# A change to a kernel

A Trainium2 kernel in raw Bass. Each change is traced through the code before it is run; then its result is given, and at the end why.

## The inputs

From the reference program:

~~~python
D_MODEL = 1024
BATCH = 1
SEQ = 256
DEPTH = 2
PLE_DIM = 256
HEAD_DIM = 64
SB_WIDTH = D_MODEL // 4
SB_HEADS = SB_WIDTH // HEAD_DIM
MLA_WIDTH = D_MODEL // 2
MLA_HEADS = MLA_WIDTH // HEAD_DIM
MLA_NOPE_DIM = 64
MLA_ROPE_DIM = 32
MLA_V_DIM = HEAD_DIM
MLA_Q_RANK = 384
MLA_KV_RANK = 256
CONV_WIDTH = D_MODEL // 4
CONV_K = 3
MIX_WIDTH = SB_WIDTH + MLA_WIDTH + CONV_WIDTH
IN_SIZES = (SB_WIDTH, SB_WIDTH, SB_WIDTH,
            MLA_Q_RANK, MLA_KV_RANK, MLA_ROPE_DIM,
            CONV_WIDTH, CONV_WIDTH, CONV_WIDTH)
IN_WIDTH = sum(IN_SIZES)
D_FF = 2816
Q_BLOCK = 128
ROPE_BASE = 10000.0
EPS = 1e-6
NEG_INF = -1e30
GRID_W = 64
CTX_LEN = 256
N_MIXERS = 4
ROPE_THETA = 10000.0
NORM_EPS = 1e-6
NEG_INF_2 = -1e30
DA_HEADS = D_MODEL // (2 * HEAD_DIM)
DA_V_DIM = 2 * HEAD_DIM
SWA_HEADS = D_MODEL // HEAD_DIM
SWA_KV_HEADS = 4
SWA_WINDOW = 128
GA_HEADS = D_MODEL // HEAD_DIM
GA_KV_HEADS = 4
NA_HEADS = D_MODEL // HEAD_DIM
NA_ROWS = 8
NA_COLS = 16
N_GROUPS = 4
def setup_inputs(seed=0):
    out = dict(first_inputs(seed))
    for name, value in second_inputs(seed + 1).items():
        if name != "x":
            out[name + "_2"] = value
    return out
def setup_inputs(seed=0):
    import zlib
    import numpy as np
    out = dict(_drawn_inputs(seed))
    spreads = {}
    factors = {'g_mla_q': 6.288,
     'g_mla_kv': 4.125,
     'g_ffn2_post': 2.867,
     'g_ple_pre': 3.799,
     'mod_b_2': 4.044,
     'norm1_g_2': 8.0,
     'norm2_g_2': 8.0,
     'a_lam_2': 5.555,
     'a_subln_g_2': 8.0,
     'b_sink_2': 8.0,
     'moe_router_g_b_2': 8.0,
     'moe_router_e_b_2': 8.0,
     'final_g_2': 2.887}
    for name, (base, spread) in spreads.items():
        noise = np.random.default_rng([zlib.crc32(name.encode()), seed]).standard_normal(out[name].shape)
        drawn = base * np.exp(spread * noise) if base else spread * noise
        out[name] = jnp.asarray(drawn.astype(out[name].dtype))
    for name, factor in factors.items():
        out[name] = (out[name] * factor).astype(out[name].dtype)
    return out
~~~

## The kernel

This version passes the check below. Parts that the changes do not touch are left out, as marked.

~~~python
from contextlib import ExitStack
import numpy as np
import concourse.bass as bass
from concourse import mybir
F32 = mybir.dt.float32
I32 = mybir.dt.int32
ALU = mybir.AluOpType
ACT = mybir.ActivationFunctionType
AX = mybir.AxisListType.X
ENG = mybir.EngineType
P = 128
D = 1024
KT = D // P
S = 256
# ... lines 15 to 32 left out
    def up(self, *what):
        self.count[1] += self.each
        self.table[(self.name,) + what] = self.count[1]
        return self.sem, self.each
    def at(self, *what):
        return self.sem, self.known[(self.name,) + what] if self.known else 1
# ... lines 39 to 41 left out
    def last(self):
        return self.sem, self.n
# ... lines 44 to 46 left out
    "pe_project": "pr_tile pr_rot kv_block", "pe_values": "v_tile", "pe_attend": "sc_done tw_turned av_done", "pe_out": "o_turned out_tile",
# ... lines 48 to 114 left out
    at, where = 0, {}
# ... lines 116 to 121 left out
class Kernel:
# ... lines 123 to 130 left out
        self.ps = stack.enter_context(nc.psum_tensor("ps", [P, 8, BANK], F32))
# ... lines 132 to 151 left out
    def first_memory(self):
# ... lines 153 to 207 left out
        tmp = [t[:, 0, 0:P] for t in (self.cvb, self.cvc, self.cvh)]
# ... lines 209 to 221 left out
        at = self.offset
# ... lines 223 to 251 left out
        self.h2 = self.take(KT, 2 * S)
        self.Q, self.K, self.V = (self.take(KT, 2 * S) for _ in range(3))
# ... lines 254 to 258 left out
        self.pr2 = self.take(2, 2 * BANK)
        self.at = self.take(2, 4 * P)
# ... lines 261 to 282 left out
        at = (i * DEPTH + l) * KT
        return self.cols[:, at:at + KT]
    def gain_mla(self, l):
        at = P
        return self.cols[:, at + l * 3:at + l * 3 + 3], self.cols[:, at + 6 + l * 2:at + 6 + l * 2 + 2]
    def conv_w(self, l, i, j):
        at = P + 10 + (l * 3 + i) * 2 + j
        return self.cols[:, at:at + 1]
    def mod_col(self, l, which, k, s):
        at = l * 48 + which * 8 + k
# ... lines 293 to 302 left out
def act_setup(k):
    act, s, a = k.nc.scalar, k.s, k.a
    for i, (dst, parts) in enumerate(k.rows):
        r0 = 0
        for v in parts:
            act.dma_start(dst[r0:r0 + v.shape[0], :], v).then_inc(*s[f"rows{i}"].up())
# ... lines 309 to 336 left out
def pe_setup(k):
# ... lines 338 to 340 left out
    for i, (src, parts) in enumerate(k.rows):
        n = sum(v.shape[0] for v in parts)
        pe.wait_ge(s[f"rows{i}"].sem, 16 * len(parts))
        pe.transpose(k.ps[:, 4 + i, 0:n], src[0:n, :], k.c["ident"][0:n, 0:n]).then_inc(*s["cols_turned"].up(i))
# ... lines 345 to 353 left out
    V, s = k.nc.vector, k.s
# ... lines 355 to 367 left out
    V, s = k.nc.vector, k.s
# ... lines 369 to 372 left out
    V, s = k.nc.vector, k.s
# ... lines 374 to 381 left out
    V, s = k.nc.vector, k.s
# ... lines 383 to 390 left out
    V, s, t, R = k.nc.vector, k.s, k.rope_t, slice(0, P)
# ... lines 392 to 439 left out
        last = pe.matmul(k.ps[:, 0, 0:S], k.c["ones"], k.sq[:, t, :], start=(t == 0), stop=(t == 7))
    last.then_inc(*s["post_summed"].up(l, name))
def dve_post_norm(k, l, name, y, gain):
    V, s, r = k.nc.vector, k.s, k.rscale[:, 0:S]
# ... lines 444 to 463 left out
def act_prepare(k, l, name, gain, x_ready):
    act, s = k.nc.scalar, k.s
    for t in range(KT):
        act.wait_ge(*x_ready[t])
        act.activation(k.hu[:, t, :], k.X1[:, t, :], ACT.Copy, scale=gain[:, t:t + 1]).then_inc(*s["made"].up(l, name, t))
# ... lines 469 to 507 left out
    V, s, r = k.nc.vector, k.s, k.rscale[:, S:2 * S]
# ... lines 509 to 574 left out
def sp_latent_part(k, l, i):
    sp, s, a = k.nc.sync, k.s, k.a
    uq, ukv = (a[n].rearrange("l (k p) (h w) -> p (l k) h w", p=P, h=8) for n in ("w_mla_uq", "w_mla_ukv"))
    if i == 0:
        sp.wait_ge(*(s["mx_product"].at(l - 1, "y") if l else s["setup_turned"].at("ctx", 3)))
    w, n, at, width = ((uq, 3, 0, 64), (uq, 3, 64, 32), (ukv, 2, 0, 64), (ukv, 2, 64, 64))[i]
    dst = (k.uq, k.uq_turned, k.uk, k.uv)[i].rearrange("p t (h w) -> p t h w", h=8)
# ... lines 582 to 584 left out
def pe_ffn(k, l, f):
    pe, s, ps = k.nc.tensor, k.s, k.ps
# ... lines 587 to 589 left out
    def product(c, j):
        bank = chunk_bank(c, GU_BANK[j])
# ... lines 592 to 598 left out
        for t in range(HK):
            if c == 0 and j == "P1":
                pe.wait_ge(*s["made"].at(l, name, t))
# ... lines 602 to 611 left out
    def chunk(c):
# ... lines 613 to 633 left out
        if (l, f) == (0, 0) and 1 <= c <= 4:
            if c > 1:
                pe.wait_ge(*(s["setup_out_dve"] if c % 2 == 0 else s["setup_out_act"]).at("ctx", c - 2))
# ... lines 637 to 639 left out
        if mod is not None:
            if (l, f) == (0, 0):
                pe.wait_ge(*s["setup_out_act"].at("ctx", 3))
# ... lines 643 to 702 left out
        last = pe.matmul(k.ps[:, MOD_BANK, n:n + 1], k.sq[:, 0, n * P:(n + 1) * P], k.c["ones"][:, 0:1], start=True, stop=True, skip_group_check=True)
# ... lines 704 to 716 left out
def pe_modulate(k, l, m, slot, bank):
# ... lines 718 to 720 left out
    for t in (0, 2, 4, 6, 1, 3, 5, 7):
        g = t // 2
        last = pe.matmul(k.ps[32 * g:32 * g + 32, bank, :], k.cs[:, t, :], k.mslots[slot][:, t, :], start=(t % 2 == 0), stop=(t % 2 == 1),
                         tile_position=(0, 32 * g), skip_group_check=True)
# ... lines 725 to 729 left out
        last = pe.matmul(k.ps[:, bank, at + 2 * q:at + 2 * q + 2], row[:, q * P:(q + 1) * P], k.c["sel"], start=True, stop=True, skip_group_check=True)
    last.then_inc(*s["mod_turned"].up(l, m))
def dve_modulation_out(k, l, m, bank, at):
    V, s = k.nc.vector, k.s
# ... lines 734 to 737 left out
def act_ffn(k, l, f, gain, x_ready):
    act, s, ps = k.nc.scalar, k.s, k.ps
# ... lines 740 to 752 left out
    for t in range(KT):
        act.wait_ge(*x_ready[t])
        act.activation(k.hu[:, t, :], k.X1[:, t, :], ACT.Copy, scale=gain[:, t:t + 1]).then_inc(*s["made"].up(l, name, t))
# ... lines 756 to 812 left out
    V, s = k.nc.vector, k.s
# ... lines 814 to 818 left out
    V, s = k.nc.vector, k.s
# ... lines 820 to 827 left out
    V, s = k.nc.vector, k.s
# ... lines 829 to 850 left out
def dve_token_sums(k, l, f):
    V, s = k.nc.vector, k.s
    name, t_sum, hu = f"ffn{f}", s["t_sum"], k.hu
    T1, T2, T3, T4 = k.xt
    for t in (0, 2):
        V.wait_ge(*s["made"].at(l, name, t + 1))
        V.tensor_tensor(T1[:, t:t + 2, :], hu[:, t:t + 2, P:S], hu[:, t:t + 2, 0:P], ALU.subtract).then_inc(*t_sum.up(l, f, 1))
    V.wait_ge(*s["made"].at(l, name, KT - 1))
# ... lines 859 to 864 left out
    V, s, sq = k.nc.vector, k.s, k.sq
# ... lines 866 to 870 left out
def dve_ffn(k, l, f):
    V, s, ps = k.nc.vector, k.s, k.ps
# ... lines 873 to 887 left out
    def chunk(c):
# ... lines 889 to 937 left out
    for c in range(CHUNKS):
        chunk(c)
# ... lines 940 to 944 left out
    last = CHUNKS - 1
# ... lines 946 to 962 left out
    for n in (1, 0):
# ... lines 964 to 966 left out
        V.tensor_scalar(k.diag[:, n, :], k.c["ident"], k.rpost[:, n:n + 1], None, ALU.mult).then_inc(*s["y_diag"].up(l, f, n))
# ... lines 968 to 976 left out
    half, n = HALF_OF[name], IN_AT[name][1]
# ... lines 978 to 981 left out
    bank = SCORE_BANKS[g]
# ... lines 983 to 990 left out
        at, n = IN_AT[name]
        sp.dma_start(mixer_weight(k, name), win[:, l * KT:(l + 1) * KT, at:at + n]).then_inc(*s[f"arrive{HALF_OF[name]}"].up("in", l, name))
    def load_out(i):
        half = (2, 3, 0, 1)[i]
# ... lines 995 to 1025 left out
def pe_mixer(k, l):
    pe, s, c, ps, h = k.nc.tensor, k.s, k.c, k.ps, k.h
    done, on = s["mx_product"], s["mx_pe"]
    def product(name, j, dst, src):
        w = mixer_weight(k, name)
        for t in range(KT):
            last = pe.matmul(dst, w[:, t, j * P:(j + 1) * P], src[:, t, :], start=(t == 0), stop=(t == KT - 1), skip_group_check=True)
# ... lines 1033 to 1035 left out
    for t in range(KT):
        pe.wait_ge(*s["made"].at(l, "mix", t))
        for bank, name in enumerate(("q", "k")):
# ... lines 1039 to 1047 left out
        last = product("cq", j, k.banks(4, 2, S)[:, j, :], k.hu)
# ... lines 1049 to 1054 left out
    for t in (0, 2, 4, 6, 1, 3, 5, 7):
        r = slice(32 * (t // 2), 32 * (t // 2) + 32)
        last = pe.matmul(ps[r, 7, 0:S], w[:, t, 256:288], h[:, t, :], start=(t % 2 == 0), stop=(t % 2 == 1), tile_position=(0, 32 * (t // 2)), skip_group_check=True)
# ... lines 1058 to 1060 left out
        last = pe.matmul(ps[:, 5, 0:S], c["ones"], k.sq[:, t, :], start=(t == 0), stop=(t == 2), skip_group_check=True)
# ... lines 1062 to 1064 left out
    for hd in range(4):
        r = slice(64 * (hd % 2), 64 * (hd % 2) + 64)
        pe.matmul(ps[:, hd % 2, (hd // 2) * S:(hd // 2 + 1) * S], k.sbk[r, hd // 2, 0:P], k.sbq[r, hd // 2, :], start=True, stop=True, skip_group_check=True)
        last = pe.matmul(ps[:, 2 + hd % 2, (hd // 2) * P:(hd // 2 + 1) * P], k.sbk[r, hd // 2, P:S], k.sbq[r, hd // 2, P:S],
                         start=True, stop=True, skip_group_check=True)
# ... lines 1070 to 1072 left out
        last = pe.matmul(ps[:, 6, 0:S], c["ones"], k.sq[:, 3 + t, :], start=(t == 0), stop=(t == 1), skip_group_check=True)
# ... lines 1074 to 1104 left out
    for i, m in enumerate(("sum4", "rot_sum")):
        last = pe.matmul(ps[ROPE, TURN_BANKS[2], i * S:(i + 1) * S], c[m], k.kr, start=True, stop=True, tile_position=(0, 64), skip_group_check=True)
# ... lines 1107 to 1145 left out
    for hd in range(4):
        o = slice(64 * (hd % 2), 64 * (hd % 2) + 64)
        at = 2 * (hd % 2) + hd // 2
        pe.matmul(ps[o, 3, (hd // 2) * S:(hd // 2 + 1) * S], k.sbv[:, 0, hd * 64:(hd + 1) * 64], az[:, at, 0:S], start=(hd // 2 == 0), stop=False, skip_group_check=True)
        last = pe.matmul(ps[o, 3, (hd // 2) * S + P:(hd // 2 + 1) * S], k.sbv[:, 1, hd * 64:(hd + 1) * 64], az[:, at, S:S + P],
                         start=False, stop=True, skip_group_check=True)
    last.then_inc(*on.up(l, "sb_out"))
    for g in range(6):
        sc, _, _, h0, i = score_group(k, g)
        pe.wait_ge(*s["mx_dve"].at(l, "probs", g))
        for j in range(4):
            v = sc[:, j // 2, (j % 2) * P:(j % 2 + 1) * P] if i == 0 else sc[:, j, :]
            last = pe.transpose(ps[:, SCORE_BANKS[g], j * P:(j + 1) * P], v, c["ident"])
# ... lines 1159 to 1163 left out
    for hd in range(8):
        o = slice(64 * (hd % 2), 64 * (hd % 2) + 64)
        b, col = 2 + hd // 4, (hd // 2 % 2) * S
        pe.matmul(ps[o, b, col:col + S], k.v[:, 0, hd * 64:(hd + 1) * 64], k.pt[:, hd, 0:S], start=(hd // 2 % 2 == 0), stop=False, skip_group_check=True)
        last = pe.matmul(ps[o, b, col + P:col + S], k.v[:, 1, hd * 64:(hd + 1) * 64], k.pt[:, hd, S:S + P], start=False, stop=True, skip_group_check=True)
# ... lines 1169 to 1181 left out
def act_mixer(k, l):
    act, s, ps = k.nc.scalar, k.s, k.ps
    up, on = s["mx_act"], s["mx_pe"]
# ... lines 1185 to 1211 left out
    for dst, banks, name in ((k.qh, Q_BANKS, "qh"), (k.kh, K_BANKS, "kh")):
        act.wait_ge(*on.at(l, name, 1))
        for i in range(2):
            last = act.activation(every_other(dst, 1, i), k.banks(banks[1], 1, S)[64 * i:64 * i + 64, :, :], ACT.Copy)
# ... lines 1216 to 1242 left out
def dve_mixer(k, l):
    V, s, c, ps = k.nc.vector, k.s, k.c, k.ps
    up, on = s["mx_dve"], s["mx_pe"]
# ... lines 1246 to 1270 left out
    for dst, banks, name in ((k.qh, Q_BANKS, "qh"), (k.kh, K_BANKS, "kh")):
        V.wait_ge(*on.at(l, name, 0))
        for i in range(2):
            last = V.tensor_copy(every_other(dst, 0, i), k.banks(banks[0], 1, S)[64 * i:64 * i + 64, :, :])
# ... lines 1275 to 1282 left out
    for i in range(4):
        r = slice(32 * i, 32 * i + 32)
        last = V.tensor_tensor(k.qh[R, :, :].rearrange("p (r i) s -> p r i s", r=2)[:, :, i, :], t1[r, :, :], t2[r, :, :], ALU.add)
# ... lines 1286 to 1372 left out
def sp_query_weights(k, i):
    sp, s = k.nc.sync, k.s
    sp.dma_start(k.qweights[i], columns(k.a["a_w_qkv_2"][0], 512 * i)).then_inc(*s[f"slot{i}"].up("chunk", i))
def pe_ple(k, l):
    pe, s, ps = k.nc.tensor, k.s, k.ps
# ... lines 1378 to 1386 left out
    for t in range(KT):
        pe.wait_ge(*s["made"].at(l, "ple", t))
# ... lines 1389 to 1396 left out
    for t in range(2):
        for i in range(2):
            last = pe.transpose(ps[:, 2, i * S + t * P:i * S + (t + 1) * P], k.pin[:, t, i * P:(i + 1) * P], k.c["ident"])
# ... lines 1400 to 1432 left out
    V, s = k.nc.vector, k.s
# ... lines 1434 to 1470 left out
def act_context_shifts(k):
    act, s = k.nc.scalar, k.s
    for t in range(KT):
        H = k.h2[:, t, S:2 * S]
        act.wait_ge(*s["t_normed"].at("a0", t, 1))
        act.activation(H, H, ACT.Identity, bias=k.mod_col(0, 0, t, 1)).then_inc(*s["t_made"].up("a0", t, 1))
def pe_context_queries(k, tiles):
# ... lines 1478 to 1480 left out
    for j in tiles:
        if j % 4 == 0:
            pe.wait_ge(*s[f"slot{j // 4}"].at("chunk", j // 4))
        if j == 0:
            pe.wait_ge(*s["t_made"].at("a0", KT - 1, 1))
        pe.wait_ge(*free[j])
        for t in range(KT):
            last = pe.matmul(k.ps[:, CONTEXT_BANKS[j], 0:S], k.qweights[j // 4][:, t, j % 4 * P:(j % 4 + 1) * P], k.h2[:, t, S:2 * S],
# ... lines 1489 to 1497 left out
def sp_chunk(k, n, slot, src, *before):
# ... lines 1499 to 1502 left out
    dst = k.slots2[slot][:, 0:width].rearrange("p (a b) -> p a b", a=src.shape[1])
    sp.dma_start(dst, src).then_inc(*s[f"slot{slot}"].up("chunk", n))
def chunk_view(k, slot, width):
    return k.slots2[slot][:, 0:KT * width].rearrange("p (k f) -> p k f", k=KT)
def columns(w, at, n=512):
# ... lines 1508 to 1515 left out
def act_modulated(k, tag, which, l, streams):
# ... lines 1517 to 1521 left out
    for t in range(KT):
        for st in streams:
            H = k.h2[:, t, st * S:(st + 1) * S]
            act.wait_ge(*s["t_normed"].at(tag, t, st))
            act.activation(H, H, ACT.Identity, bias=k.mod_col(l, which, t, st)).then_inc(*s["t_made"].up(tag, t, st))
def dve_modulated(k, tag, which, l, streams):
    V, s = k.nc.vector, k.s
# ... lines 1529 to 1531 left out
        at = l * 48 + which * 8 + 8
# ... lines 1533 to 1538 left out
    for t in range(KT):
        for st in streams:
            c = slice(st * S, (st + 1) * S)
            V.scalar_tensor_tensor(k.h2[:, t, c], k.x[:, t, c], k.lnA[:, st, t:t + 1], r[:, c], ALU.mult, ALU.mult).then_inc(*s["t_normed"].up(tag, t, st))
def pe_project(k, tag, first, slots, ntok, tiles, dup=False, made=None, behind=None):
    pe, s = k.nc.tensor, k.s
    def rotate(j):
        pe.wait_ge(*s["pr_copied"].at(tag, j))
        if j >= 2:
            pe.wait_ge(*s["pr_sin"].at(tag, j - 2))
        elif behind:
            pe.wait_ge(*s["pr_sin"].at(behind, 6 + j))
        pe.matmul(k.ps[:, 4 + j % 2, 0:S], k.c["rotx"], k.pr2[:, j % 2, 0:S], start=True, stop=True, skip_group_check=True).then_inc(*s["pr_rot"].up(tag, j))
    n = tiles * 64 if dup else 512
    for j in range(tiles):
        w = chunk_view(k, slots[j // 4], n) if slots else k.qweights[j // 4]
        if slots and j % 4 == 0:
            pe.wait_ge(*s[f"slot{slots[j // 4]}"].at("chunk", first + j // 4))
        if not slots and j == 1:
            pe.wait_ge(*s["c_out"].at(7))
        if j >= 4:
            pe.wait_ge(*s["pr_out"].at(tag, j - 4))
        elif behind:
            pe.wait_ge(*s["pr_out"].at(behind, 4 + j))
        halves = ((0, 64), (64, 64)) if dup else ((0, P),)
        for o, m in halves:
            c0 = j * 64 if dup else (j % 4) * P
            for t in range(KT):
                if made is not None and j == 0:
                    pe.wait_ge(*made[t])
                last = pe.matmul(k.ps[o:o + m, j % 4, 0:ntok], w[:, t, c0:c0 + m], k.h2[:, t, 0:ntok], start=(t == 0), stop=(t == KT - 1),
                                 tile_position=(0, o), skip_group_check=True)
        last.then_inc(*s["pr_tile"].up(tag, j))
        if j > 0:
            rotate(j - 1)
    rotate(tiles - 1)
def act_project(k, tag, dst, ntok, tiles, behind=None):
    for j in range(tiles):
        act_project_tile(k, tag, dst, ntok, j, behind)
def factor_of(tag):
    return 0.125 if tag == "q0" else 1.0
def act_project_tile(k, tag, dst, ntok, j, behind=None):
    act, s = k.nc.scalar, k.s
    act.wait_ge(*s["pr_tile"].at(tag, j))
    if j >= 2:
        act.wait_ge(*s["pr_out"].at(tag, j - 2))
    elif behind:
        act.wait_ge(*s["pr_out"].at(behind, 6 + j))
    act.activation(k.pr2[:, j % 2, 0:S], k.ps[:, j % 4, 0:S], ACT.Copy).then_inc(*s["pr_copied"].up(tag, j))
    if ntok > S:
        act.activation(dst[:, j, S:2 * S], k.ps[:, j % 4, S:2 * S], ACT.Copy, scale=factor_of(tag)).then_inc(*s["pr_copied"].up(tag, j, "ctx"))
def dve_project(k, tag, dst, ntok, tiles):
    for j in range(tiles):
        dve_project_tile(k, tag, dst, ntok, j)
def dve_project_tile(k, tag, dst, ntok, j):
    V, s, f = k.nc.vector, k.s, factor_of(tag)
    tmp = k.pr2[:, j % 2, 0:S]
    V.wait_ge(*(s["pr_copied"].at(tag, j, "ctx") if ntok > S else s["pr_copied"].at(tag, j)))
    V.scalar_tensor_tensor(dst[:, j, 0:S], k.ps[:, j % 4, 0:S], f, k.c["cosx"], ALU.mult, ALU.mult).then_inc(*s["pr_cos"].up(tag, j))
    V.wait_ge(*s["pr_rot"].at(tag, j))
    V.scalar_tensor_tensor(tmp, k.ps[:, 4 + j % 2, 0:S], f, k.c["sinx"], ALU.mult, ALU.mult).then_inc(*s["pr_sin"].up(tag, j))
# ... lines 1600 to 1605 stand in the diff
    for c in range(0, cols, 512):
        m = min(512, cols - c)
        slot = slots[c // 512]
        w = chunk_view(k, slot, m)
        pe.wait_ge(*s[f"slot{slot}"].at("chunk", first + c // 512))
        for t in range(4):
            if n >= 2:
                pe.wait_ge(*s["v_out_act" if n % 2 else "v_out_dve"].at(tag, n - 2))
            for i in range(KT):
                last = pe.matmul(k.ps[:, 6 + n % 2, 0:m], k.h2[:, i, t * P:(t + 1) * P], w[:, i, :], start=(i == 0), stop=(i == KT - 1), skip_group_check=True)
            last.then_inc(*s["v_tile"].up(tag, n))
            n += 1
def act_values(k, tag, l, cols):
    act, s = k.nc.scalar, k.s
    for n in range(1, cols // min(512, cols) * 4, 2):
        m = min(512, cols)
        act.wait_ge(*s["v_tile"].at(tag, n))
        act.activation(k.vtok[l][:, n % 4, n // 4 * 512:n // 4 * 512 + m], k.ps[:, 6 + n % 2, 0:m], ACT.Copy).then_inc(*s["v_out_act"].up(tag, n))
def dve_values(k, tag, l, cols):
    V, s = k.nc.vector, k.s
    for n in range(0, cols // min(512, cols) * 4, 2):
        m = min(512, cols)
        V.wait_ge(*s["v_tile"].at(tag, n))
# ... lines 1629 to 1633 left out
def kv_part(k, v, m, half):
    at, n = (v * P, P) if v < 4 else ((v - 4) // 2 * S, S)
    return chunk_view(k, (2 if v < 4 else 4) + m, 512)[:, HK * half:HK * half + HK, at:at + n]
def kv_sums(k, v):
    return k.kvS[0 if v < 4 else 1]
def pe_keys_values(k):
    pe, s, ps, h = k.nc.tensor, k.s, k.ps, k.h2
# ... lines 1641 to 1650 left out
    def rotate(v):
        for j, made, bank in ((v, s["pr_copied"].at("k0", v), 4), (v + 4, u.at(v, "21"), 5)):
            pe.wait_ge(*made)
            pe.wait_ge(*(s["pr_sin"].at("k0", j - 1) if v else s["pr_sin"].at("q0", bank + 2)))
            pe.matmul(ps[:, bank, 0:S], k.c["rotx"], k.pr2[:, bank - 4, 0:S], start=True, stop=True, skip_group_check=True).then_inc(*s["pr_rot"].up("k0", j))
    for v in range(KV):
        if v % 4 == 0:
            for n in range(2):
                pe.wait_ge(*s[f"slot{2 + v // 2 + n}"].at("chunk", 2 + v // 2 + n))
        if v == 0:
            pe.wait_ge(*s["pr_out"].at("q0", 4))
# ... lines 1662 to 1665 left out
        if v == 0:
            pe.wait_ge(*s["pr_out"].at("q0", 6))
            pe.wait_ge(*s["kv_tokens"].at(4))
        else:
            pe.wait_ge(*(s["pr_cos"].at("k0", v - 1) if v < 5 else s["v_out_act"].at("v0", v - 5)))
        product(v, "P5")
        pe.wait_ge(*s["kv_sum"].at(v if v < 4 else v - v % 2, 3))
        pe.wait_ge(*(u.at(v - 1, "u2") if v else s["pr_out"].at("q0", 7)))
# ... lines 1674 to 1687 left out
def act_keys_values(k):
    act, s, ps = k.nc.scalar, k.s, k.ps
    for v in range(KV):
# ... lines 1691 to 1696 left out
        if v < 4:
            act.wait_ge(*(s["pr_out"].at("k0", v - 1) if v else s["pr_out"].at("q0", 6)))
            act.activation(k.pr2[:, 0, 0:S], ps[:, kv_bank(v, "P2"), 0:S], ACT.Copy).then_inc(*s["pr_copied"].up("k0", v))
# ... lines 1700 to 1702 left out
def dve_kv_tokens(k, i):
    V, s, up, h = k.nc.vector, k.s, k.s["kv_tokens"], k.h2
    T1, T2, T3, T4 = (k.kvT[:, n, :, :] for n in range(4))
    if i == 1:
        V.wait_ge(*s["t_made"].at("a0", KT - 1, 1))
        V.wait_ge(*s["t_made"].at("a0", HK - 1, 0))
    if i == 4:
        V.wait_ge(*s["t_made"].at("a0", KT - 1, 0))
# ... lines 1711 to 1715 left out
def dve_kv_sum(k, v, i):
    V, w = k.nc.vector, k.s["kv_sum"]
# ... lines 1718 to 1722 left out
    if i == 1:
        for n in range(2):
            slot = (2 if v < 4 else 4) + n
            V.wait_ge(*k.s[f"slot{slot}"].at("chunk", slot))
# ... lines 1727 to 1734 left out
def dve_keys_values(k):
    V, s, ps = k.nc.vector, k.s, k.ps
    block, u, snap = s["kv_block"], s["kv_u"], s["kv_snap"]
    p1, p5, p7 = k.kv_snaps
    def cos(j, src):
        V.tensor_tensor(k.K[:, j, 0:S], src, k.c["cosx"], ALU.mult).then_inc(*s["pr_cos"].up("k0", j))
    def turned(v):
        for j, bank in ((v, 4), (v + 4, 5)):
            tmp = k.pr2[:, bank - 4, 0:S]
            V.wait_ge(*s["pr_rot"].at("k0", j))
            V.tensor_tensor(tmp, ps[:, bank, 0:S], k.c["sinx"], ALU.mult).then_inc(*s["pr_sin"].up("k0", j))
            V.wait_ge(*s["pr_sin"].last())
            V.tensor_tensor(k.K[:, j, 0:S], k.K[:, j, 0:S], tmp, ALU.add).then_inc(*s["pr_out"].up("k0", j))
    for v in range(KV):
        ahead = {0: 1, 1: 2, 2: 3, 3: 4, 5: 6}.get(v)
        at = (v - 4) // 2 * S
        if v < 4:
            to12, to21, to22 = k.K[:, v, S:2 * S], k.pr2[:, 1, 0:S], k.K[:, v + 4, S:2 * S]
# ... lines 1753 to 1773 left out
        if v < 4:
            V.wait_ge(*s["pr_copied"].at("k0", v))
# ... lines 1776 to 1781 left out
        if 1 <= v < 4:
            V.wait_ge(*s["pr_out"].at("k0", v + 3))
        V.tensor_tensor(to21, k.kvu2, ps[:, kv_bank(v, "P4"), 0:S], ALU.add).then_inc(*u.up(v, "21"))
        if v < 4:
            V.wait_ge(*u.last())
            cos(v + 4, k.pr2[:, 1, 0:S])
# ... lines 1788 to 1797 left out
def pe_attend(k, l, items):
    pe, s, ps = k.nc.tensor, k.s, k.ps
    N, maps, behind = len(items), 2 if l else 1, 3 if l else 4
    for n in range(N + behind):
        if n < N:
# ... lines 1803 to 1805 left out
            for m in range(2):
                r = slice(64 * m, 64 * m + 64)
                last = pe.matmul(ps[:, 2 * (n % 2) + m, 0:nk], k.Q[r, q, t * P:(t + 1) * P], k.K[r, kt, k0:k0 + nk], start=True, stop=(l == 0), skip_group_check=True)
            if l:
                for m in range(2):
                    last = pe.matmul(ps[:, 2 * (n % 2) + m, 0:S], k.c["ident"], k.c[f"swa{t}"][:, 0:S], start=False, stop=True, skip_group_check=True)
            last.then_inc(*s["sc_done"].up(l, n))
        i = n - behind
        if i >= 0:
# ... lines 1815 to 1825 left out
            else:
                for j in range(4):
                    for m in range(2):
                        last = pe.matmul(ps[64 * m:64 * m + 64, b, 0:P], k.vtok[1][:, j, kt * 64:(kt + 1) * 64], k.at[:, m, j * P:(j + 1) * P],
                                         start=(j == 0), stop=(j == 3), tile_position=(0, 64 * m), skip_group_check=True)
            last.then_inc(*s["av_done"].up(l, i))
        i = n - 2
        if 0 <= i < N:
            nk = items[i][4]
            pr = probs(k, i, nk)
            for m in range(maps):
# ... lines 1837 to 1841 left out
                for j in range(nk // P):
                    last = pe.transpose(ps[:, b, j * P:(j + 1) * P], pr[:, m, j * P:(j + 1) * P], k.c["ident"])
                last.then_inc(*s["tw_turned"].up(l, i, m))
def dve_attend_a(k, items):
    V, s, ps = k.nc.vector, k.s, k.ps
    N = len(items)
# ... lines 1848 to 1877 left out
def act_attend_a(k, items):
    act, s, ps = k.nc.scalar, k.s, k.ps
    N = len(items)
# ... lines 1881 to 1905 left out
    V, s, ps = k.nc.vector, k.s, k.ps
# ... lines 1907 to 1934 left out
def act_attend_b(k, items):
    act, s, ps = k.nc.scalar, k.s, k.ps
    N, l = len(items), 1
    for n in range(N + 3):
# ... lines 1939 to 1958 left out
        if i >= 0:
            q, t = items[i][0], items[i][1]
            act.wait_ge(*s["av_done"].at(l, i))
            act.activation(k.h2[:, q, t * P:(t + 1) * P], ps[:, 6 + i % 2, 0:P], ACT.Copy).then_inc(*s["av_out_act"].up(l, i))
# ... lines 1963 to 1973 left out
    V, s = k.nc.vector, k.s
# ... lines 1975 to 1982 left out
def pe_attention_a_end(k):
    pe, s = k.nc.tensor, k.s
    for n in range(8):
# ... lines 1986 to 1989 left out
        for j in range(4):
            last = pe.transpose(k.ps[:, n % 4, j * P:(j + 1) * P], rows_of(k)[:, t, (h0 + j) * P:(h0 + j + 1) * P], k.c["ident"])
        last.then_inc(*s["o_turned"].up(n))
class Routing:
# ... lines 1994 to 1998 left out
    def choice_tiles(self):
# ... lines 2000 to 2004 left out
        self.before = self.small(nt, 32)
        self.nb, self.nbb, self.base, self.ibase = self.small(1), self.small(P), self.small(33), self.small(33).bitcast(I32)
# ... lines 2007 to 2026 left out
class Picked(Routing):
    def __init__(self, k, l):
        self.numbers(l)
        V, K = k.Vflat, k.Kflat
        self.V, self.at, self.end = V, 0, 4096
# ... lines 2032 to 2041 left out
        self.shifts = K[:, 0:2048].rearrange("p (s k c) -> p s k c", s=2, k=KT)
        self.scaled = [K[:, at:at + 512] for at in (2048, 2560, 0, 512, 1024, 1536, 1024, 1536)]
        self.root, self.rootT = K[:, 3648:3776], K[:, 3776:3904]
        self.squares = k.at[:, 1, :]
        self.yring = k.at.rearrange("p a b -> p (a b)")
        self.wsh = K[:, 3072:3648].rearrange("p (s k e) -> p s k e", s=2, k=KT)
# ... lines 2048 to 2054 left out
        V = k.Vflat
        self.V, self.at, self.end = V, 1024, 4096
# ... lines 2057 to 2072 left out
        at = k.at.rearrange("p a b -> p (a b)")
# ... lines 2074 to 2094 left out
def sp_expert_part(k, l, e, i):
# ... lines 2096 to 2099 left out
    if i < 2:
        src = w.rearrange("l e (p k) f -> p (l e) (k f)", p=P)[:, e + l * NE, :]
        dst = k.wslots[slot]
    else:
        q = P // BLOCK[l]
        src = w.rearrange("l e (q p j) d -> p (l e q) (j d)", q=q, p=P)[:, (e + l * NE) * q:(e + l * NE + 1) * q, :]
        dst = k.wslots[slot].rearrange("p (q d) -> p q d", q=q)
    sp.dma_start(dst, src).then_inc(*s[f"slot{slot}"].up("expert", l, e))
def sp_experts_rows(k, m, first):
    sp, s, l = k.nc.sync, k.s, m.l
    for p in range(3 * NE):
        if p == 10:
            sp_wait_first_gated(k, m)
        elif p != 11:
            sp.wait_ge(*(first[ROW_SLOTS[p]] if p < 10 else s["moe_ended"].at(l, "expert", (p - 10) // 3)))
        sp_expert_part(k, l, p // 3, p % 3)
# ... lines 2116 to 2133 left out
    pe, s, ps, c, l, nt = k.nc.tensor, k.s, k.ps, k.c, m.l, m.nt
# ... lines 2135 to 2144 left out
    V, r, nt = k.nc.vector, k.s["r_dve"], m.nt
# ... lines 2146 to 2155 left out
def dve_choice(k, m):
    V, s, ps, c, l, nt, BL = k.nc.vector, k.s, k.ps, k.c, m.l, m.nt, m.BL
# ... lines 2158 to 2190 left out
    V.tensor_scalar(m.base, ps[:, b_base, 0:33], float(BL), None, ALU.mult).then_inc(*r.up())
    V.tensor_copy(m.ibase, ps[:, b_base, 0:33]).then_inc(*r.up(l, "based"))
    V.wait_ge(*r.last())
    V.tensor_tensor(m.pos, ps[:, b_ranks, 0:nt * 32].rearrange("p (t e) -> p t e", t=nt), m.base[:, 0:32].unsqueeze(1).broadcast_to([P, nt, 32]), ALU.add).then_inc(*r.up())
# ... lines 2195 to 2201 left out
    V, s, l = k.nc.vector, k.s, m.l
# ... lines 2203 to 2215 left out
    nc, last = k.nc, MAXROWS // m.BL
# ... lines 2217 to 2220 left out
def pe_project_picked(k, m, first, slots, src):
    pe, s, ps = k.nc.tensor, k.s, k.ps
    for j in range(KT):
        slot = slots[j // 4]
        w = chunk_view(k, slot, 512)
        if j % 4 == 0:
            pe.wait_ge(*s[f"slot{slot}"].at("chunk", first + j // 4))
# ... lines 2228 to 2246 left out
    pe, s, ps = k.nc.tensor, k.s, k.ps
# ... lines 2248 to 2250 left out
        for half in range(2):
# ... lines 2252 to 2266 left out
        last = k.nc.tensor.matmul(k.ps[:, 3, 144 + t:145 + t], sq[:, t * P:(t + 1) * P], k.c["ones"][:, 0:1], start=False, stop=stop, skip_group_check=True)
# ... lines 2268 to 2281 left out
        last = pe_turn_piece(k, m, t, i)
# ... lines 2283 to 2286 left out
    return k.nc.tensor.matmul(k.ps[:, HALF_BANKS[t, i // 4], (i % 4) * P:(i % 4 + 1) * P], m.scaled[i][:, t * P:(t + 1) * P], k.c["ident"], start=(i % 4 == 0), stop=False,
                              is_transpose=True, skip_group_check=True)
# ... lines 2289 to 2291 left out
def pe_shift_half(k, m, t, half):
    R = slice(32 * t, 32 * t + 32)
    k.nc.tensor.matmul(k.ps[:, HALF_BANKS[t, half], :], m.rootT[R, :], m.shift_rows[R, t // 2, 512 * half:512 * half + 512], start=False, stop=True,
                       tile_position=(32 * t, 0), skip_group_check=True).then_inc(*k.s["xs_shifted"].up(t, half))
def pe_finish_rows(k, m):
    pe, s = k.nc.tensor, k.s
    pe.wait_ge(*s["xs_root"].at())
    pe.transpose(k.ps[:, 1, 0:P], m.root, k.c["ident"]).then_inc(*s["xs_turned"].up("root"))
# ... lines 2300 to 2303 left out
    for t, half in HALVES[:4]:
# ... lines 2305 to 2307 left out
    for t, half in HALVES[4:]:
# ... lines 2309 to 2311 left out
def act_project_picked(k, m):
    act, s, ps = k.nc.scalar, k.s, k.ps
    for i in range(KT):
# ... lines 2315 to 2322 left out
        for st in range(2):
            c = slice(st * S, (st + 1) * S)
# ... lines 2325 to 2339 left out
    V, s = k.nc.vector, k.s
# ... lines 2341 to 2353 left out
def dve_picked_factors(k, m):
    V, s = k.nc.vector, k.s
# ... lines 2356 to 2359 left out
    for st in range(2):
        shift = k.mod[:, 24:32, st]
        V.tensor_tensor(m.wsh[:, st, :, :], m.wr, shift.unsqueeze(2).broadcast_to([P, KT, 36]), ALU.mult)
        V.tensor_tensor(m.shifts[:, st, :, :], k.c["ident"].unsqueeze(1).broadcast_to([P, KT, P]), shift.unsqueeze(2).broadcast_to([P, KT, P]), ALU.mult).then_inc(*r.up())
# ... lines 2364 to 2373 left out
    for t, half in HALVES:
# ... lines 2375 to 2381 left out
    V, s, ps = k.nc.vector, k.s, k.ps
# ... lines 2383 to 2392 left out
def dve_places(k, m, g, wait=True):
    V = k.nc.vector
# ... lines 2395 to 2402 left out
def pe_pick_rows(k, m):
    for t in range(4):
        for q in range(4):
            last = k.nc.tensor.matmul(k.ps[32 * q:32 * q + 32, 1, 0:256], m.pick[:, t, :], m.rows[:, t, 256 * q:256 * q + 256], start=(t == 0), stop=(t == 3),
                                      tile_position=(0, 32 * q), skip_group_check=True)
    last.then_inc(m.n["x_picked"].sem, 1)
def pe_experts_picked(k, m):
    pe, s, ps, l, BL, W, F = k.nc.tensor, k.s, k.ps, m.l, m.BL, m.W, m.F
# ... lines 2411 to 2416 left out
    for e in range(NE):
# ... lines 2418 to 2422 left out
        with pe.Fori(first_block(k, m, e, ENG.PE), first_block(k, m, e + 1, ENG.PE)) as g:
            pe.wait_ge(*m.step("x_ready", g, 1, 1))
            pe.wait_ge(*m.step("hidden", g, 0, 1))
            for wv, a in ((wg, 0), (wu, F)):
                for t in range(KT):
                    for q in range(4):
                        last = pe.matmul(ps[BL * q:BL * q + BL, 0, a:a + F], m.xeT[:, t, :], wv[:, t, F * q:F * q + F], start=(t == 0), stop=(t == KT - 1),
                                         tile_position=(0, BL * q), skip_group_check=True)
# ... lines 2431 to 2435 left out
            pe.transpose(ps[:, 2, 0:P], m.hb, k.c["ident"]).then_inc(m.n["h_turned"].sem, 1)
# ... lines 2437 to 2441 left out
            for f in range(4):
                for q in range(4):
                    last = pe.matmul(ps[BL * q:BL * q + BL, 3, 0:W], m.hT[:, f, :], wd[:, f, W * q:W * q + W], start=(f == 0), stop=(f == 3),
                                     tile_position=(0, BL * q), skip_group_check=True)
            last.then_inc(m.n["down"].sem, 1)
        pe.matmul(ps[0:32, 0, 511:512], k.c["ident"][:, 0:32], k.c["ident"][:, 0:1], start=True, stop=True, skip_group_check=True).then_inc(*s["moe_ended"].up(l, "expert", e))
def act_experts_picked(k, m):
    act, s, ps, l, BL, W = k.nc.scalar, k.s, k.ps, m.l, m.BL, m.W
# ... lines 2450 to 2464 left out
    V = k.nc.vector
# ... lines 2466 to 2468 left out
    V, s, ps, l, F = k.nc.vector, k.s, k.ps, m.l, m.F
# ... lines 2470 to 2473 left out
    dve_places(k, m, 0, wait=False)
# ... lines 2475 to 2495 left out
def pool_store(k, m, b, which):
    BL, W = m.BL, m.W
# ... lines 2498 to 2521 left out
    V, s, l = k.nc.vector, k.s, m.l
    V.wait_ge(*s["moe_weighed"].at(l, t))
    V.scalar_tensor_tensor(m.g1[:, t, :], m.g2[:, t, :], m.w[:, 1, t:t + 1], m.g1[:, t, :], ALU.mult, ALU.add).then_inc(*s["moe_combined"].up(l, t))
def pe_turn_results(k, m, t, g, bank):
    pe, s, l = k.nc.tensor, k.s, m.l
    pe.wait_ge(*s["moe_combined"].at(l, t))
    for j in range(4):
        last = pe.transpose(k.ps[:, bank, j * P:(j + 1) * P], m.g1[:, t, (4 * g + j) * P:(4 * g + j + 1) * P], k.c["ident"])
    last.then_inc(*s["moe_turned"].up(l, t, g))
def dve_add_results(k, m, t, g, bank):
    V, s, l = k.nc.vector, k.s, m.l
# ... lines 2533 to 2536 left out
        last = V.scalar_tensor_tensor(X, k.ps[:, bank, j * P:(j + 1) * P], k.mod_col(l, 5, i, t // 2), X, ALU.mult, ALU.add)
    last.then_inc(*s["moe_added"].up(l, t, g))
def act_square_part(k, m, t, g):
    act, s, l = k.nc.scalar, k.s, m.l
    act.wait_ge(*s["moe_added"].at(l, t, g))
    act.activation(k.sqb[:, (2 * t + g) % 4, :].rearrange("p (j c) -> p j c", j=4), k.x[:, 4 * g:4 * g + 4, t * P:(t + 1) * P], ACT.Square).then_inc(*s["t_squared"].up("a1", t, g))
def pe_sum_part(k, t, g, bank):
    pe, s = k.nc.tensor, k.s
    pe.wait_ge(*s["t_squared"].at("a1", t, g))
    for j in range(4):
        last = pe.matmul(k.ps[:, bank, 0:P], k.c["ones"], k.sqb[:, (2 * t + g) % 4, j * P:(j + 1) * P], start=(g == 0 and j == 0), stop=(g == 1 and j == 3), skip_group_check=True)
    last.then_inc(*s["t_summed"].up("a1", t, g))
def act_root_part(k, t, bank):
    act, s = k.nc.scalar, k.s
    act.wait_ge(*s["t_summed"].at("a1", t, 1))
    act.activation(k.at[:, 0, t * P:(t + 1) * P], k.ps[:, bank, 0:P], ACT.Sqrt, scale=1.0 / D, bias=k.eps[:, 0:1]).then_inc(*s["t_root"].up("a1", t))
def dve_factor_part(k, t):
    V, s = k.nc.vector, k.s
    r = k.at[:, 0, t * P:(t + 1) * P]
    V.wait_ge(*s["t_root"].at("a1", t))
    V.reciprocal(r, r).then_inc(*s["t_recip"].up("a1", t))
def act_shift_stream(k, t, st):
    act, s = k.nc.scalar, k.s
    H = k.h2[:, t, st * S:(st + 1) * S]
    act.wait_ge(*s["t_normed"].at("a1", t, st))
    act.activation(H, H, ACT.Identity, bias=k.mod_col(1, 0, t, st)).then_inc(*s["t_made"].up("a1", t, st))
def dve_norm_stream(k, t, st):
    V, s = k.nc.vector, k.s
    c = slice(st * S, (st + 1) * S)
    V.scalar_tensor_tensor(k.h2[:, t, c], k.x[:, t, c], k.lnA[:, st, t:t + 1], k.at[:, 0, c], ALU.mult, ALU.mult).then_inc(*s["t_normed"].up("a1", t, st))
def pe_queries_between(k, m):
# ... lines 2568 to 2574 left out
    for j in range(KT):
        w = chunk_view(k, (2, 3)[j // 4], 512)
        if j % 4 == 0:
            pe.wait_ge(*s[f"slot{(2, 3)[j // 4]}"].at("chunk", 8 + j // 4))
        if j >= 4:
            pe.wait_ge(*s["pr_out"].at("q1", j - 4))
        for t in range(KT):
            if j == 0:
                pe.wait_ge(*s["t_made"].at("a1", t, 0))
            last = pe.matmul(k.ps[:, j % 4, 0:S], w[:, t, (j % 4) * P:(j % 4 + 1) * P], k.h2[:, t, 0:S], start=(t == 0), stop=(t == KT - 1), skip_group_check=True)
        last.then_inc(*s["pr_tile"].up("q1", j))
# ... lines 2586 to 2600 left out
def pe_rotate_queries(k, j):
    pe, s = k.nc.tensor, k.s
    pe.wait_ge(*s["pr_copied"].at("q1", j))
    if j >= 2:
        pe.wait_ge(*s["pr_sin"].at("q1", j - 2))
    pe.matmul(k.ps[:, 4 + j % 2, 0:S], k.c["rotx"], k.pr2[:, j % 2, 0:S], start=True, stop=True, skip_group_check=True).then_inc(*s["pr_rot"].up("q1", j))
def act_queries_between(k, m):
# ... lines 2608 to 2621 left out
    for j in range(KT):
        act_project_tile(k, "q1", k.Q, S, j)
# ... lines 2624 to 2636 left out
def dve_queries_between(k, m):
# ... lines 2638 to 2654 left out
    for j in range(KT):
        dve_project_tile(k, "q1", k.Q, S, j)
# ... lines 2657 to 2669 left out
def pe_project_rows(k, m, first, slots, src):
    pe, s, ps = k.nc.tensor, k.s, k.ps
    for j in range(KT):
        slot = slots[j // 4]
        w = chunk_view(k, slot, 512)
        if j % 4 == 0:
            pe.wait_ge(*s[f"slot{slot}"].at("chunk", first + j // 4))
# ... lines 2677 to 2693 left out
def pe_turn_rows(k, i):
    pe, s = k.nc.tensor, k.s
    pe.wait_ge(*s["out_added"].at(1, i))
    for t in range(2):
        last = pe.transpose(k.ps[:, 4 + 2 * t + i // 4, (i % 4) * P:(i % 4 + 1) * P], k.x[:, i, t * P:(t + 1) * P], k.c["ident"])
    last.then_inc(*s["xr_turned"].up(i))
def pe_row_factors(k, m):
# ... lines 2701 to 2705 left out
    for q in range(4):
        last = pe.matmul(ps[32 * q:32 * q + 32, 3, 128:384], k.c["ones"][:, 0:32], m.gates[:, 2 * q:2 * q + 2, :], start=True, stop=True,
                         tile_position=(0, 32 * q), skip_group_check=True)
# ... lines 2709 to 2719 left out
def pe_residual_rows(k):
    pe, s = k.nc.tensor, k.s
    for half in range(2):
        for t in range(2):
            pe.wait_ge(*s["xr_out"].at(t, half))
            pe.matmul(acc_bank(k, t, half), k.c["ident"], token_rows(k, t, 2 * half, 2), start=True, stop=False, skip_group_check=True)
# ... lines 2726 to 2749 left out
def dve_row_factors(k, m):
# ... lines 2751 to 2765 left out
    V.tensor_tensor(m.gates, k.c["ident"].unsqueeze(1).broadcast_to([P, KT, P]), gate.unsqueeze(2).broadcast_to([P, KT, P]), ALU.mult).then_inc(*r.up("factors"))
# ... lines 2767 to 2800 left out
def pe_pick(k, m, bank=1):
    for t in range(2):
        for q in range(4):
            rows = token_rows(k, t, 0, 4).rearrange("p u (r v c) -> p v c u r", v=4, c=2)[:, q, :, :, :]
            last = k.nc.tensor.matmul(k.ps[32 * q:32 * q + 32, bank, 0:256], m.pick[:, t, :], rows, start=(t == 0), stop=(t == 1),
                                      tile_position=(0, 32 * q), skip_group_check=True)
    last.then_inc(m.n["x_picked"].sem, 1)
def pe_turn_picked(k, m):
    for c in range(2):
        last = k.nc.tensor.transpose(k.ps[:, 1, 256 + c * P:256 + (c + 1) * P], m.xe[:, c * P:(c + 1) * P], k.c["ident"])
    last.then_inc(m.n["x_turned"].sem, 1)
def pe_put(k, m, second, stop=False):
    for q in range(4):
        R, t = slice(32 * q, 32 * q + 32), (q + second) % 2
        last = k.nc.tensor.matmul(acc_bank(k, t, q // 2)[:, q % 2, :], m.putT[R, t, :], m.yb[R, :], start=False, stop=stop,
                                  tile_position=(32 * q, 0), skip_group_check=True)
    return last
def pe_experts_rows(k, m):
# ... lines 2819 to 2824 left out
    for e in range(NE):
# ... lines 2826 to 2830 left out
        with pe.Fori(first_block(k, m, e, ENG.PE), first_block(k, m, e + 1, ENG.PE)) as g:
            pe.wait_ge(*m.step("x_ready", g, 2, 2))
            pe.wait_ge(*m.step("hidden", g, 0, 1))
            for wv, a in ((wg, 0), (wu, F)):
                for t in range(KT):
                    for q in range(4):
                        last = pe.matmul(ps[BL * q:BL * q + BL, 0, a:a + F], m.xeT[:, t, :], wv[:, t, F * q:F * q + F], start=(t == 0), stop=(t == KT - 1),
                                         tile_position=(0, BL * q), skip_group_check=True)
# ... lines 2839 to 2847 left out
            for t in range(2):
                last = pe.transpose(ps[:, 3, 256 + t * P:256 + (t + 1) * P], m.put[:, t, :], k.c["ident"])
# ... lines 2850 to 2854 left out
            pe.transpose(ps[:, 2, 0:P], m.hb, k.c["ident"]).then_inc(m.n["h_turned"].sem, 1)
# ... lines 2856 to 2858 left out
            for f in range(4):
                for q in range(4):
                    last = pe.matmul(ps[BL * q:BL * q + BL, 3, 0:W], m.hT[:, f, :], wd[:, f, W * q:W * q + W], start=(f == 0), stop=(f == 3),
                                     tile_position=(0, BL * q), skip_group_check=True)
            last.then_inc(m.n["down"].sem, 1)
        pe.matmul(ps[0:32, 0, 511:512], k.c["ident"][:, 0:32], k.c["ident"][:, 0:1], start=True, stop=True, skip_group_check=True).then_inc(*s["moe_ended"].up(l, "expert", e))
# ... lines 2865 to 2971 left out
def sp_program(k, ms, out):
# ... lines 2973 to 2988 left out
    sp_experts(k, ms[0], {2: s["kv_block"].at(3, "P2"), 3: s["kv_block"].at(3, "P4"), 4: s["kv_block"].at(KV - 1, "P2"), 5: s["kv_block"].at(KV - 1, "P4"),
                          0: s["out_tile"].at(0, 3), 1: s["out_tile"].at(0, 7), 6: s["xs_shifted"].at(*HALVES[-1]), 7: s["xs_shifted"].at(*HALVES[-1]), 9: s["out_tile"].at(0, 7)})
    w = a["b_w_qkv_2"][0]
    sp_chunk(k, 8, 2, columns(w, 0), s["moe_ended"].at(0, "expert", 30))
    sp_chunk(k, 9, 3, columns(w, 512))
    sp_chunk(k, 10, 4, columns(w, D, S))
    sp_chunk(k, 11, 5, columns(w, D + S, S), s["gathered1"].at(0, 1))
    w = a["b_w_o_2"][0]
    sp_chunk(k, 12, 0, columns(w, 0), s["moe_turned"].at(0, 3, 1))
    sp_chunk(k, 13, 1, columns(w, 512))
    sp.dma_start(k.sink, a["b_sink_2"].broadcast_to([P, 16])).then_inc(*s["sink_in"].up())
# ... lines 3000 to 3006 stand in the diff
    pe, s = k.nc.tensor, k.s
    pe_setup(k)
    for l in range(DEPTH):
        pe_ffn(k, l, 0)
        pe_mixer(k, l)
        pe_ffn(k, l, 1)
        pe_ple(k, l)
    pe_context_queries(k, (2, 3, 4, 5))
    for t in range(KT):
        pe_sums(k, "a0", t)
    pe_context_queries(k, (6, 7))
    pe.wait_ge(*s["const2"].at())
    pe_project(k, "q0", 0, None, S, 8, made=[s["t_made"].at("a0", t, 0) for t in range(KT)])
    pe_keys_values(k)
    pe.wait_ge(*s["kv_u"].at(KV - 1, "21"))
    pe.wait_ge(*s["v_out_act"].at("v0", KV - 5))
    pe_attend(k, 0, items_a())
    pe_attention_a_end(k)
    pe.wait_ge(*s["o_out"].at(7))
    pe_project_picked(k, ms[0], 6, (0, 1), k.Q)
# ... lines 3027 to 3035 stand in the diff
    pe.wait_ge(*s["av_out_act"].at(1, 15))
    pe_project_rows(k, ms[1], 12, (0, 1), k.h2)
    pe_residual_rows(k)
    pe_count(k, ms[1])
    pe_experts_rows(k, ms[1])
def act_program(k, ms):
    act, s = k.nc.scalar, k.s
    act_setup(k)
    ready = first_x(k)
    for l in range(DEPTH):
# ... lines 3046 to 3055 left out
    act_context_queries(k, (2, 3, 4, 5))
    act_modulated(k, "a0", 0, 0, (0,))
    act_context_queries(k, (6, 7))
    act_project(k, "q0", k.Q, S, 8)
    act_keys_values(k)
    act_attend_a(k, items_a())
    act_attention_a_end(k)
    router_load(k, act, ms[0])
    act.dma_start(*ms[0].const3).then_inc(*s["const30"].up(0))
    act_project_picked(k, ms[0])
# ... lines 3066 to 3072 stand in the diff
    act_router_rows(k, ms[1])
    act_experts_rows(k, ms[1])
    act_final(k)
def dve_program(k, ms):
    V, s = k.nc.vector, k.s
    dve_setup(k)
    for l in range(DEPTH):
        dve_ffn(k, l, 0)
        dve_mixer(k, l)
        dve_ffn(k, l, 1)
        dve_ple(k, l)
    V.wait_ge(*s["added"].last())
    dve_modulated(k, "a0", 0, 0, (0,))
    V.wait_ge(*s["const2"].at())
    dve_first_queries(k)
    dve_keys_values(k)
    dve_attend_a(k, items_a())
    dve_attention_a_end(k)
    dve_project_picked(k, ms[0])
# ... lines 3092 to 3098 stand in the diff
    dve_project_rows(k, ms[1])
    dve_router_rows(k, ms[1])
    dve_experts_rows(k, ms[1])
    dve_final(k, ms[1])
def pool_program(k, ms):
    pool, s = k.nc.gpsimd, k.s
    pool_setup(k)
    for l in range(DEPTH):
        pool_prepare(k, l, "mix", added_before(k, l, "ffn0"))
        pool_mixer(k, l)
        if l == 1:
# ... lines 3110 to 3140 left out
~~~

## The check

Each version is built for the chip and then run in the instruction-level simulator with its race detector on. The run must end, and the outputs must be finite and agree with the reference within bounds. A version can fail by a data race, a semaphore race, a deadlock, NaN or inf, wrong values, a read of memory that it has not written, or a refusal by the build. The simulator fills memory that was never written with NaN and refuses most reads of bytes that still belong to an earlier tile.

## Change 1, to the kernel above

~~~diff
--- before.py
+++ after.py
@@ -1600,6 +1600,51 @@
     V.wait_ge(*s["pr_cos"].last())
     V.wait_ge(*s["pr_sin"].last())
     V.tensor_tensor(dst[:, j, 0:S], dst[:, j, 0:S], tmp, ALU.add).then_inc(*s["pr_out"].up(tag, j))
+def pe_keys_twice(k):
+    pe, s, ps = k.nc.tensor, k.s, k.ps
+    w = chunk_view(k, 4, S)
+    pe.wait_ge(*s["slot4"].at("chunk", 10))
+    for b in range(2):
+        pe.wait_ge(*s["pr_out"].at("q1", 4 + b))
+        for t in range(KT):
+            if b == 0:
+                pe.wait_ge(*s["t_made"].at("a1", t, 1))
+            last = pe.matmul(ps[:, b, :], w[:, t, b * P:(b + 1) * P], k.h2[:, t, :], start=(t == 0), stop=(t == KT - 1), skip_group_check=True)
+        last.then_inc(*s["pr_tile"].up("k1", b))
+    for j in range(4):
+        base, half = k.pr2[:, j // 2, 0:2 * S], slice(j % 2 * 64, j % 2 * 64 + 64)
+        pe.wait_ge(*s["pr_copied"].at("k1", j // 2))
+        if j < 2:
+            pe.wait_ge(*s["pr_out"].at("q1", 6 + j))
+        else:
+            pe.wait_ge(*s["pr_out"].at("k1", j - 2))
+            pe.wait_ge(*s["pr_copied"].at("k1", j - 2, "ctx"))
+        for o in (0, 64):
+            pe.matmul(ps[o:o + 64, 2 + j % 2, :], k.c["ident"][:, half], base, start=True, stop=True, tile_position=(0, o), skip_group_check=True)
+        for o in (0, 64):
+            last = pe.matmul(ps[o:o + 64, 4 + j % 2, 0:S], k.c["rotx"][:, half], base[:, 0:S], start=True, stop=True, tile_position=(0, o), skip_group_check=True)
+        last.then_inc(*s["pr_rot"].up("k1", j))
+def act_keys_twice(k):
+    act, s, ps = k.nc.scalar, k.s, k.ps
+    for b in range(2):
+        act.wait_ge(*s["pr_tile"].at("k1", b))
+        act.wait_ge(*s["pr_out"].at("q1", 6 + b))
+        act.activation(k.pr2[:, b, 0:2 * S], ps[:, b, :], ACT.Copy).then_inc(*s["pr_copied"].up("k1", b))
+    for j in range(4):
+        act.wait_ge(*s["pr_cos"].at("k1", j))
+        act.activation(k.K[:, j, S:2 * S], ps[:, 2 + j % 2, S:2 * S], ACT.Copy).then_inc(*s["pr_copied"].up("k1", j, "ctx"))
+def dve_keys_twice(k):
+    V, s, ps = k.nc.vector, k.s, k.ps
+    for j in range(4):
+        dst, tmp = k.K[:, j, 0:S], k.pr2[:, j % 2, 2 * S:3 * S]
+        V.wait_ge(*s["pr_rot"].at("k1", j))
+        if j >= 2:
+            V.wait_ge(*s["pr_out"].at("k1", j - 2))
+        V.tensor_tensor(dst, ps[:, 2 + j % 2, 0:S], k.c["cosx"], ALU.mult).then_inc(*s["pr_cos"].up("k1", j))
+        V.tensor_tensor(tmp, ps[:, 4 + j % 2, 0:S], k.c["sinx"], ALU.mult).then_inc(*s["pr_sin"].up("k1", j))
+        V.wait_ge(*s["pr_cos"].last())
+        V.wait_ge(*s["pr_sin"].last())
+        V.tensor_tensor(dst, dst, tmp, ALU.add).then_inc(*s["pr_out"].up("k1", j))
 def pe_values(k, tag, first, slots, cols):
     pe, s = k.nc.tensor, k.s
     n = 0
@@ -3000,7 +3045,7 @@
     router_load(k, sp, ms[1])
     sp.dma_start(*ms[1].const3).then_inc(*s["const31"].up(1))
     done, probs_read = s["sc_done"].at(1, 15), s["tw_turned"].at(1, 15, 1)
-    sp_experts_rows(k, ms[1], {2: s["pr_tile"].at("q1", 3), 3: s["pr_tile"].at("q1", 7), 4: s["pr_tile"].at("k1", 3), 5: s["v_tile"].at("v1", 3),
+    sp_experts_rows(k, ms[1], {2: s["pr_tile"].at("q1", 3), 3: s["pr_tile"].at("q1", 7), 4: s["pr_tile"].at("k1", 1), 5: s["v_tile"].at("v1", 3),
                                7: done, 9: done, 6: probs_read, 0: s["out_tile"].at(1, 3), 1: s["out_tile"].at(1, 7), 8: s["out_tile"].at(1, 7)})
     sp_final(k, out)
 def pe_program(k, ms):
@@ -3027,9 +3072,10 @@
     pe_count(k, ms[0])
     pe_experts_picked(k, ms[0])
     pe_queries_between(k, ms[0])
-    pe_project(k, "k1", 10, (4,), 2 * S, 4, dup=True, made=[s["t_made"].at("a1", t, 1) for t in range(KT)], behind="q1")
+    pe_keys_twice(k)
     pe_values(k, "v1", 11, (5,), S)
     pe.wait_ge(*s["pr_out"].at("k1", 3))
+    pe.wait_ge(*s["pr_copied"].at("k1", 3, "ctx"))
     pe.wait_ge(*s["v_out_dve"].at("v1", 2))
     pe.wait_ge(*s["v_out_act"].at("v1", 3))
     pe_attend(k, 1, items_b())
@@ -3066,7 +3112,7 @@
     act_router_picked(k, ms[0])
     act_experts_picked(k, ms[0])
     act_queries_between(k, ms[0])
-    act_project(k, "k1", k.K, 2 * S, 4, behind="q1")
+    act_keys_twice(k)
     act_values(k, "v1", 1, S)
     act_attend_b(k, items_b())
     act_project_rows(k, ms[1])
@@ -3092,7 +3138,7 @@
     dve_router_picked(k, ms[0])
     dve_experts_picked(k, ms[0])
     dve_queries_between(k, ms[0])
-    dve_project(k, "k1", k.K, 2 * S, 4)
+    dve_keys_twice(k)
     dve_values(k, "v1", 1, S)
     V.wait_ge(*s["sink_in"].at())
     dve_attend_b(k, items_b())
~~~

### Trace

1. The diff, in order:
 - `pe_keys_twice`: PE writes banks 0 and 1 at 512 columns, then banks 2/3 and 4/5. It reads slot 4, `h2`, `pr2`, `ident` and `rotx`, and raises `pr_tile` and `pr_rot`.
 - `act_keys_twice`: copies banks 0/1 into `pr2[:, b, 0:512]`, then banks 2/3 columns 256:512 into `K`. It raises `pr_copied` under (b) and (j,"ctx").
 - `dve_keys_twice`: `K[:, j, 0:S]` and `pr2[:, j%2, 512:768]`; raises `pr_cos`, `pr_sin`, `pr_out`.
 - `sp_experts_rows`: slot 4 is released by `pr_tile` (k1,1) instead of (k1,3).
 - The three programs call the new functions, and PE gains a wait on `pr_copied` (k1,3,"ctx").

2. Shapes. `self.pr2 = self.take(2, 2 * BANK)`. BANK is the last extent of `ps [P, 8, BANK]` F32, and a bank holds 512 fp32, so each half of `pr2` has 1024 columns. Base is 0:512 and tmp is 512:768: inside the half and disjoint. Every PE output is at most 512 fp32 in one bank.

3. Weights. Chunk 10 is `columns(w, D, S)` into slot 4, and `chunk_view(k, 4, S)` uses width 256. The old call also used n = 4*64 = 256 on this slot. b=0 takes columns 0:128 (heads 0, 1) and b=1 takes 128:256 (heads 2, 3). For head j, `j // 2` picks the base and `j % 2 * 64` the rows. Head 3 gives base 1, rows 64:128, weight columns 192:256, which is what the old `c0 = j * 64` gave.

4. Is the duplication right? lhsT `ident[:, half]` is 128x64, so out[o+i, n] = base[half+i, n], written at o=0 and at o=64. Both partition halves hold the head, as before. The turned part is out[o+i] = sum over k of rotx[k, half+i] base[k]. Formerly it was the sum of rotx[k, o+i] dup[k]. These agree if `rotx` consists of two equal 64-blocks. The table's construction is left out, but the same `rotx` turns Q tiles holding two 64-wide heads, and formerly turned both copies of one key head, which `pe_attend` reads through r = 64m for either m. Equal blocks are what that use requires. `cosx` and `sinx` are applied to the same output rows as before. The values agree up to fp32 rounding.

5. PSUM groups. The o=0 matmul writes quadrants 0 and 1; o=64 writes quadrants 2 and 3. Each has start and stop set. Does the second clear the first? The Trainium skill's page on PSUM limits the clearing to the quadrants written, so the halves are independent. M=64 with `tile_position=(0, o)` starts at partition o, a legal column tile.

6. Banks on entry. q1 tile j used bank j%4 and rotation bank 4+j%2. PE waits `pr_out` (q1,4) before bank 0 and (q1,5) before bank 1. `pr_out` on DVE follows the cosine read, and that read waited for ACT's `pr_copied`, so both readers are done. j=0 waits `pr_out` (q1,6) for banks 2 and 4; j=1 waits (q1,7) for banks 3 and 5. DVE's read of the rotation bank precedes `pr_out` too.

7. Inputs of the wide matmul. `h2[:, t, :]` spans both streams. b=0 waits `t_made` (a1,t,1) for each t; stream 0 was awaited in `pe_queries_between` under `if j == 0`. b=1 needs no more, since PE has already passed those waits.

8. ACT copying into `pr2[:, b, 0:512]`: may q1 still use that half? Tile 6 used half 0 and tile 7 half 1. ACT waits `pr_out` (q1,6+b), after the PE rotation read, the sine write and the add. It is closed for both. For columns 512:768, the tail of `act_queries_between` and the layout of aliases are left out; printed uses of `pr2` in q1 stop at S.

9. Trips of the j loop. At j=0, PE waits `pr_copied` (k1,0) and fills banks 2 and 4; `pr_rot` sits on the last matmul. The Trainium skill's TensorE page says matmuls complete in program order, so the bank 2 pair is finished as well. DVE reads bank 2 columns 0:256 and raises `pr_cos`. Could ACT read bank 2 at the same time, a collision even at other columns? `act.wait_ge(*s["pr_cos"].at("k1", j))` puts ACT after DVE. Meanwhile DVE reads bank 4 and PE fills banks 3 and 5: different banks.
 At j=2, base is `pr2[:, 1]`, with the wait on `pr_copied` (k1,1). Bank 2 has two prior readers, covered by `pr_out` (k1,0) and `pr_copied` (k1,0,"ctx"); bank 4 is covered by `pr_out` as well. j=3 does likewise with (k1,1) on banks 3 and 5.

10. DVE's own hazards. tmp at j=2 reuses half 0; `pr_out` (k1,0) is awaited, so the add that read it is complete. Before each add, `pr_cos.last()` and `pr_sin.last()` are awaited. tmp never overlaps base, which PE may still read for j=1 while DVE writes tmp of j=0.

11. Deadlock? ACT finishes both base copies before any "ctx" copy. The second needs `pr_tile` (k1,1), which PE raises before the j loop and which depends only on q1 and `t_made`. ctx j needs `pr_cos` j, which needs `pr_rot` j, which needs ctx j-2. The chain runs backwards to j=0 and 1, where, beside the wait on `pr_copied` (k1,0), only q1 waits stand. There is no cycle.

12. Counters. ACT's keys are (k1,0), (k1,1), then (k1,0..3,"ctx"), distinct and raised by one engine in the order PE needs. (k1,1) is now the last `pr_tile` key; SP's slot 4 wait names it, and b=1 is the last reader of slot 4. The printed waits name no key that vanished. A waiter in left-out lines cannot be judged.

13. Handover to attention. Formerly DVE's `pr_out` implied the ctx copy; that implication is gone. PE now waits `pr_copied` (k1,3,"ctx") before `pe_attend`, covering K columns 256:512 and ACT's reads of banks 2 and 3. Banks 0 and 1 were released by the base copies awaited at j=0 and j=2; banks 4 and 5 by `pr_out` (k1,3). ACT and DVE touch probabilities only after `sc_done`, which comes after all of this.

14. `pe_values` on banks 6 and 7 starts after the stream 1 `t_made` waits, as before. K's first 2048 columns alias the picked routing tiles, whose printed PE uses precede these keys in PE order, and the K writers follow `pr_rot`.

15. Weighing: the riskiest new access is ACT's read of bank 2+j%2 beside DVE's read of the same bank, closed by the `pr_cos` wait. Next is PE's rewrite at j+2, closed by the pair `pr_out` and "ctx". What remains is unseen aliasing of `pr2` 512:768. The forecast is that the version passes.

Verdict before the run: it passes the check (chance of passing: 87 in 100).

### Result

The version passed the check. It also gave the right result on a Trainium2 chip.

## Why change 1 passed

A near version failed with a data race:

~~~text
PsumBankConflict: PSUM bank conflict (core 0): Activation READ(ps) and the earlier DVE READ(ps) both use PSUM bank 2, partitions 0-31, and nothing orders them: the earlier instruction is DVE instruction #2037 and engine Activation is only synchronized with DVE instructions through #2036.
Prior Instruction I-26282 : DVE TensorTensor wait:S[pe_project]>=99 out=[dt.float32@arena_set+39427:[[53200, 128], [1, 256]]] in=[dt.float32@ps_set+1024:[[4096, 128], [1, 256]], dt.float32@arena_set+29513:[[53200, 128], [1, 256]]] op=AluOpType.mult  update:S[dve_project]++1
[cut]
~~~

From that version to this one:

~~~diff
--- before.py
+++ after.py
@@ -1632,5 +1632,5 @@
         act.activation(k.pr2[:, b, 0:2 * S], ps[:, b, :], ACT.Copy).then_inc(*s["pr_copied"].up("k1", b))
     for j in range(4):
-        act.wait_ge(*s["pr_rot"].at("k1", j))
+        act.wait_ge(*s["pr_cos"].at("k1", j))
         act.activation(k.K[:, j, S:2 * S], ps[:, 2 + j % 2, S:2 * S], ACT.Copy).then_inc(*s["pr_copied"].up("k1", j, "ctx"))
 def dve_keys_twice(k):
~~~

The riskiest place is PSUM bank `2 + j % 2`. DVE reads its columns 0:256 for the cosine product, and ACT reads columns 256:512 of the same bank. The Trainium skill's PSUM page says two engines collide on the same bank and quadrant, reads against reads included, even at disjoint columns. So `pr_rot`, raised when PE has written the bank, is not enough: it releases both readers together.

The passing version has ACT wait on `s["pr_cos"].at("k1", j)`, which DVE raises on completing that read. The near version waited on `pr_rot`. Its message names an Activation READ and DVE instruction #2037, a `TensorTensor` with `op=AluOpType.mult` and input `ps_set+1024`, 256 columns. With 512 columns per bank that is bank 2, so j is 0 or 2. Activation was synchronized with DVE only through #2036, one short.

The old `dve_project_tile` ordered the pair the other way: when `ntok > S`, DVE waited for ACT's "ctx" copy. That order left with the old call. The new one lets DVE read first, and PE's wait on "ctx" of j-2 then guards the rewrite. The added wait on (k1, 3, "ctx") keeps `pe_attend` from starting before ACT's last copy into K.

The trace in hindsight. The forecast was right. Step 9 decided it: it asked whether ACT could read bank 2 beside DVE "even at other columns" and closed that with the `pr_cos` wait, the line whose absence the near run reports. Step 11 is false where it says `pr_tile` (k1,1) "depends only on q1 and `t_made`": PE first waits for `s["slot4"].at("chunk", 10)`, so a DMA arrival also stands at the root. No cycle came of it. Step 4 inferred equal 64-blocks of `rotx` with its table left out, and step 8 left the aliasing of `pr2` columns 512:768 open; the passing run and correct chip result settle both for this version.

To carry over. When a change reorders who reads a PSUM bank, check that ACT and DVE reads of one bank and quadrant are ordered against each other, as by a completion wait, not both released by the PE increment, even at disjoint columns.
